# A change to a kernel

A Trainium2 kernel in Tile. Each change is traced through the code before it is run; then its result is given, and at the end why.

## The inputs

From the reference program:

~~~python
D_MODEL = 1024
BATCH = 1
SEQ = 2048
DEPTH = 1
DEC_BATCH = 1
DEC_SEQ = 64
PAST_LEN = 4096
CHUNK = 64
Q_BLOCK = 128
H_A = 4
DK_A = 64
DV_A = 2 * DK_A
W_A = H_A * DV_A
H_B = 4
DK_B = 128
DV_B = 128
W_B = H_B * DV_B
QK_A = H_A * 2 * DK_A
QK_B = H_B * DK_B
W_IN = 2 * QK_A + 2 * W_A + 2 * QK_B + 2 * W_B + 2 * D_MODEL
EPS = 1e-6
kernel_name = "hybrid_diffattn_retention_stream_step"
_drawn_inputs = setup_inputs
def setup_inputs(seed: int = 0) -> dict:
    key = jax.random.key(seed)
    ks = jax.random.split(key, 20)
    f32 = jnp.float32
    nrm = lambda k, shape: jax.random.normal(k, shape, f32)
    return {
        "x_prompt": nrm(ks[0], (BATCH, SEQ, D_MODEL)),
        "x_sample": nrm(ks[1], (DEC_BATCH, DEC_SEQ, D_MODEL)),
        "cache_k_diff": nrm(ks[2], (DEPTH, DEC_BATCH, PAST_LEN, H_A, 2, DK_A)),
        "cache_v_diff": nrm(ks[3], (DEPTH, DEC_BATCH, PAST_LEN, H_A, DV_A)),
        "state_ret": nrm(ks[4], (DEPTH, DEC_BATCH, H_B, DK_B, DV_B)),
        "norm_g": 1.0 + 0.02 * nrm(ks[5], (DEPTH, D_MODEL)),
        "w_in": nrm(ks[6], (DEPTH, D_MODEL, W_IN)) * D_MODEL ** -0.5,
        "b_gate": 0.01 * nrm(ks[7], (DEPTH, 2, D_MODEL)),
        "qn_g": 1.0 + 0.02 * nrm(ks[8], (DEPTH, DK_A)),
        "kn_g": 1.0 + 0.02 * nrm(ks[9], (DEPTH, DK_A)),
        "lam_q1": 0.1 * nrm(ks[10], (DEPTH, DK_A)),
        "lam_k1": 0.1 * nrm(ks[11], (DEPTH, DK_A)),
        "lam_q2": 0.1 * nrm(ks[12], (DEPTH, DK_A)),
        "lam_k2": 0.1 * nrm(ks[13], (DEPTH, DK_A)),
        "subln_g": 1.0 + 0.02 * nrm(ks[14], (DEPTH, DV_A)),
        "w_o_diff": nrm(ks[15], (DEPTH, W_A, D_MODEL)) * W_A ** -0.5,
        "w_o_ret": nrm(ks[16], (DEPTH, W_B, D_MODEL)) * W_B ** -0.5,
        "w_out": nrm(ks[17], (DEPTH, D_MODEL, D_MODEL)) * D_MODEL ** -0.5,
    }
def setup_inputs(seed=0):
    import zlib
    import numpy as np
    out = dict(_drawn_inputs(seed))
    spreads = {}
    factors = {'b_gate': 8.0, 'qn_g': 8.0, 'lam_q1': 8.0, 'lam_q2': 3.18, 'subln_g': 8.0}
    for name, (base, spread) in spreads.items():
        noise = np.random.default_rng([zlib.crc32(name.encode()), seed]).standard_normal(out[name].shape)
        drawn = base * np.exp(spread * noise) if base else spread * noise
        out[name] = __import__('jax').numpy.asarray(drawn.astype(out[name].dtype))
    for name, factor in factors.items():
        out[name] = (out[name] * factor).astype(out[name].dtype)
    return out
~~~

## The kernel

This version passes the check below. Parts that the changes do not touch are left out, as marked.

~~~python
from contextlib import ExitStack
import numpy as np
import concourse.bass as bass
import concourse.tile as tile
from concourse import mybir
F32 = mybir.dt.float32
F32R = mybir.dt.float32r
F16 = mybir.dt.float16
AF = mybir.ActivationFunctionType
ALU = mybir.AluOpType
AX = mybir.AxisListType
PSUM = bass.MemoryType.PSUM
T = 2048
NS = 64
TT = T + NS
D = 1024
KC = 8
PAST = 4096
EPS = 1e-6
SLOPES = [2.0 ** -2, 2.0 ** -4, 2.0 ** -6, 2.0 ** -8]
GAMMA = [1.0 - 2.0 ** (-5.0 - h) for h in range(4)]
KB_SCALE = 128.0 ** -0.5
GW = 264
FARW = 1920
NEAR0 = 384
ROWS = 8
BUFS = {"raw": 2, "sq": 1, "thi": 2, "tlo": 2, "ev": 2, "q": 2, "K": 4, "V": 4, "ath": 2, "atl": 2,
        "ws": 4, "w": 12, "r_o": 1, "r_sq": 1, "r_y": 1, "state": 2,
        "mm": 2, "s": 2, "at": 2, "pv": 1, "tp": 1,
        "oz": 9, "og": 17, "gt": 6, "m": 18, "xt": 2, "yt": 2}
LAT = 250.0
DMA_LAT = 2600.0
QUANT = 6
XFLY = 5
class Res:
    def __init__(self, n):
        self.free = [0.0] * n
class Task:
    def __init__(self, gen, prio, seq):
        self.gen, self.prio, self.seq, self.wake = gen, prio, seq, 0.0
class Hybrid:
    def __init__(self, tc, ins, outs):
        self.tc = tc
        self.nc = tc.nc
        self.i = ins
        self.o = outs
        self.pe = self.act = self.dve = self.pool = self.dma = 0.0
        self.tasks = []
        self.seq = 0
        self.res = {k: Res(n) for k, n in BUFS.items()}
        self.res["row"] = Res(ROWS)
        self.live = {"z": 0, "w": 0, "r": 0}
        self.done = set()
    def spawn(self, gen, prio, zone=None):
        if zone:
            gen = self.counted(gen, zone)
            self.live[zone] += 1
        self.seq += 1
        self.tasks.append(Task(gen, prio, self.seq))
    def counted(self, gen, zone):
        yield from gen
        self.live[zone] -= 1
    def loop(self):
        while self.tasks:
            self.tasks.sort(key=lambda t: (t.prio, t.seq))
            best = None
            for t in self.tasks:
                if t.wake() if callable(t.wake) else t.wake <= self.pe:
                    best = t
                    break
            if best is None:
                self.pe = min(t.wake for t in self.tasks if not callable(t.wake))
                continue
# ... lines 74 to 78 left out
    def take(self, tag, k=1):
        r = self.res[tag]
        if len(r.free) < k:
            yield lambda: len(r.free) >= k
        r.free.sort()
        t = r.free[k - 1]
        del r.free[:k]
        if t > self.pe:
            yield t
    def has(self, *tags):
        return all(self.res[t].free for t in tags)
    def give(self, tag, t, k=1):
        self.res[tag].free += [t] * k
    def P(self, cycles):
        self.pe += cycles / 2.4 + 2.5
        return self.pe + LAT
    def A(self, n, ready=0.0, extra=0.0):
        self.act = max(self.act, ready) + 0.9 * n + 60 + extra
        return self.act + LAT
    def V(self, n, ready=0.0, rate=1.05):
        self.dve = max(self.dve, ready) + rate * n + 65
        return self.dve + LAT
    def G(self, n, ready=0.0):
        self.pool = max(self.pool, ready) + 2.4 * n + 100
        return self.pool + LAT
    def ld(self, dst, src, nbytes=0):
        self.nc.sync.dma_start(dst, src)
        self.dma = max(self.dma, self.pe) + nbytes / 300.0
        return self.dma + DMA_LAT
    st = ld
    def psum(self, tag):
        return self.pp.tile([128, 512], F32, tag=tag, name=tag, bufs=BUFS[tag])
    def sb(self, pool, shape, tag, name=None, dt=F32):
        return pool.tile(shape, dt, tag=tag, name=name or tag, bufs=BUFS.get(tag) or ROWS)
    def row(self, name="row"):
        return self.ap.tile([128, 1024], F32, tag="row", name=name, bufs=ROWS)
# ... lines 115 to 129 left out
    def consts(self):
        nc, i = self.nc, self.i
        cp = self.cp
        def c(name, shape, dt=F32):
            return cp.tile(shape, dt, tag=name, name=name)
        yield 2000
        self.ones = c("ones", [128, 128])
        nc.vector.memset(self.ones, 1.0 / 128.0)
        self.epst = c("epst", [128, 1])
        nc.vector.memset(self.epst, EPS)
        self.fold = c("fold", [128, 64])
        self.ld(self.fold, i["c_fold"])
        self.rzeta = c("rzeta", [128, 8])
        self.ld(self.rzeta, i["c_rzeta"])
        self.qscale = c("qscale", [128, 8])
        for h in range(4):
            nc.vector.memset(self.qscale[:, 2 * h:2 * h + 2], 0.125 / SLOPES[h])
        self.gq = c("gq", [128, 1])
        qn = i["qn_g"].rearrange("o d -> d o")
        self.ld(self.gq[0:64, :], qn)
        self.ld(self.gq[64:128, :], qn)
        self.gk = c("gk", [128, 64])
        self.ld(self.gk, i["kn_g"][0].partition_broadcast(128))
        self.bg = c("bg", [128, 2, 8])
        self.ld(self.bg, i["b_gate"][0].rearrange("a (c p) -> p a c", p=128))
        self.gsub = c("gsub", [128, 1])
        self.ld(self.gsub, i["subln_g"].rearrange("o d -> d o"))
        nc.vector.tensor_scalar_mul(self.gsub, self.gsub, 0.8)
        lam4 = self.row("lam4")[:, :256].rearrange("p (a d) -> p a d", a=4)
        for j, n in enumerate(["lam_q1", "lam_k1", "lam_q2", "lam_k2"]):
            self.ld(lam4[:, j, :], i[n][0].partition_broadcast(128))
        ls = c("ls", [128, 2])
        lj = self.row("lj")[:, :64]
        for j in range(2):
            nc.vector.tensor_tensor_reduce(
                out=lj, in0=lam4[:, 2 * j, :], in1=lam4[:, 2 * j + 1, :], scale=1.0,
                scalar=0.0, op0=ALU.mult, op1=ALU.add, accum_out=ls[:, j:j + 1])
        le = c("le", [128, 2])
        nc.scalar.activation(le, ls, AF.Exp)
        lam = c("lam", [128, 1])
        nc.vector.tensor_sub(lam, le[:, 0:1], le[:, 1:2])
        nc.vector.tensor_scalar_add(lam, lam, 0.2)
        self.nlam = c("nlam", [128, 1])
        nc.vector.tensor_scalar_mul(self.nlam, lam, -1.0)
        self.lsam = c("lsam", [128, 1])
        nc.vector.memset(self.lsam[0:64, :], 1.0)
        nc.vector.tensor_copy(self.lsam[64:128, :], self.nlam[64:128, :])
    def rsqrt_small(self, ms, n, ready, mul=None):
        nc = self.nc
        sp = self.sp
        r = ms.shape[0]
        y = sp.tile([128, 8], F32, tag="sm_y", name="sm_y")[:r, :n]
        t = sp.tile([128, 8], F32, tag="sm_t", name="sm_t")[:r, :n]
        nc.scalar.activation(y, ms, AF.Ln)
        nc.scalar.activation(y, y, AF.Exp, scale=-0.5)
        self.A(n, ready)
        yield self.A(n)
        nc.vector.tensor_mul(t, y, y)
        nc.vector.tensor_mul(t, t, ms)
        nc.vector.tensor_scalar(t, t, -0.5, 1.5, op0=ALU.mult, op1=ALU.add)
        if mul is not None:
            nc.vector.tensor_mul(y, y, mul)
            self.V(n)
        nc.vector.tensor_mul(y, y, t)
        for _ in range(4):
            self.tr = self.V(n, self.act)
        return y
    def xtiles(self, half):
        i = self.i
        t = [(i["x_prompt"][0, 1024 * half + 128 * j:1024 * half + 128 * j + 128, :], 128,
              j // 4, (j % 4) * 128) for j in range(8)]
        if half == 0:
            t.append((i["x_sample"][0], 64, 1, 512))
        return t
    def x_alloc(self, seg):
        xp = self.xp
        n = (512, 576)[seg]
        self.xh[seg] = xp.tile([128, KC, n], F32R, tag=f"xh{seg}", name=f"xh{seg}")
        self.xl[seg] = xp.tile([128, KC, n], F32R, tag=f"xl{seg}", name=f"xl{seg}")
    def x_prep(self, half):
        nc = self.nc
        self.xq = []
        self.xfly = 0
        yield from self.take("row", 2)
        gn = self.row("gn")
        jk = self.row("xjk")
        self.ld(gn, self.i["norm_g"][0].partition_broadcast(128), 1 << 19)
        tiles = self.xtiles(half)
        left = [len(tiles)]
        for j, (src, r, seg, col) in enumerate(tiles):
            yield lambda: self.xfly < XFLY
            self.xfly += 1
            yield from self.take("row")
            xt = self.row("xt")[:r]
            self.xq.append(None)
            self.spawn(self.x_norm(j, xt, jk, gn, self.ld(xt, src, 4096 * r), r, seg, col, left), 1, "w")
        yield lambda: left[0] == 0
        self.give("row", self.pool + LAT, 2)
    def x_norm(self, j, xt, jk, gn, t, r, seg, col, left):
        nc = self.nc
        yield t
        ss = self.sp.tile([128, 1], F32, tag="x_ss", name="x_ss")[:r]
        nc.scalar.activation(jk[:r], xt, AF.Square, accum_out=ss)
        yield self.A(1024, self.pe, 100)
        nc.vector.tensor_scalar(ss, ss, 1.0 / D, EPS, op0=ALU.mult, op1=ALU.add)
        t = self.V(1, self.act)
        yield t
        rs = yield from self.rsqrt_small(ss, 1, t)
        t = self.tr
        yield t
        nc.vector.tensor_scalar_mul(xt, xt, rs)
        t = self.V(512, t)
        yield t
        nc.gpsimd.tensor_mul(xt, xt, gn[:r])
        self.xq[j] = (xt, self.G(1024, t), r, seg, col)
        left[0] -= 1
    def x_tile(self, j):
        nc = self.nc
        yield lambda: len(self.xq) > j and self.xq[j] is not None
        xt, t, r, seg, col = self.xq[j]
        yield t
        for q in range(2):
            tag = "tp" if q == 0 else "pv"
            yield from self.take(tag)
            tp = self.psum(tag)
            for c in range(4):
                nc.tensor.transpose(tp[:, c * r:(c + 1) * r],
                                    xt[:, (4 * q + c) * 128:(4 * q + c + 1) * 128],
                                    self.ident[:r, :r])
                t = self.P(256)
            pv = tp[:, :4 * r].rearrange("p (c t) -> p c t", c=4)
            hi = self.xh[seg][:, 4 * q:4 * q + 4, col:col + r]
            lo = self.xl[seg][:, 4 * q:4 * q + 4, col:col + r]
            nc.scalar.copy(hi, pv)
            nc.vector.tensor_sub(lo, pv, hi.bitcast(F32))
            t2 = self.V(4 * r, self.A(4 * r, t))
            self.give(tag, t2)
        self.give("row", t)
        self.xfly -= 1
        self.xt_ready.append(t2)
    def x_tiles(self, n):
        for j in range(n):
            if j == 0 or j == 4:
                yield lambda: self.seg_free[j // 4] is not None
                yield self.seg_free[j // 4]
                self.seg_free[j // 4] = None
                self.x_alloc(j // 4)
            yield from self.x_tile(j)
    def w_prep(self, c0):
        nc = self.nc
        for q in range(4):
            yield from self.take("ws")
            st = self.sb(self.wp, [128, 2, 256], "ws")
            t = self.ld(st, self.i["w_in"][0, 256 * q:256 * q + 256, c0:c0 + 256]
                        .rearrange("(c p) n -> p c n", p=128), 1 << 18)
            yield from self.take("w", 2)
            if t > self.pe:
                yield t
            h = self.sb(self.wp, [128, 2, 256], "w", "wh", F32R)
            l = self.sb(self.wp, [128, 2, 256], "w", "wl", F32R)
            nc.scalar.copy(h, st)
            t = self.A(512, self.pe)
            if self.wn < 4:
# ... lines 293 to 295 left out
            else:
                nc.gpsimd.tensor_sub(l, st, h.bitcast(F32))
                t = self.G(512, t)
            self.wn += 1
            self.give("ws", t)
            self.wq.append((h, l, t))
    def w_loader(self):
        self.wn = 0
        for half in range(2):
            for c0 in self.order[half]:
                yield from self.w_prep(c0)
    def w_unit(self, us, c):
        if len(us) <= c // 2:
            yield lambda: len(self.wq) > 0
            us.append(self.wq.pop(0))
        u = us[c // 2]
        if u[2] > self.pe:
            yield u[2]
        return u[0][:, c % 2], u[1][:, c % 2]
    def mm_group(self, ps, n, us, wsl, x, wfirst, last):
        nc = self.nc
        seg, xsl = x
        for c in range(KC):
            a, b = yield from self.w_unit(us, c)
            a, b = a[:, wsl], b[:, wsl]
            xh, xl = self.xh[seg][:, c, xsl], self.xl[seg][:, c, xsl]
            ops = ((a, xh), (a, xl), (b, xh)) if wfirst else ((xh, a), (xh, b), (xl, a))
            for i, (p, q) in enumerate(ops):
                nc.tensor.matmul(ps, p, q, start=c == 0 and i == 0, stop=c == KC - 1 and i == 2)
                self.P(n)
            if c % 2:
                if last:
                    self.give("w", self.pe + LAT, 2)
                if c < KC - 1:
                    yield self.pe
    def natural(self, half, fin, fresh=False):
        us = []
        tiles = self.xtiles(half)
        for j, (src, r, seg, col) in enumerate(tiles):
            if fresh:
                yield lambda: len(self.xt_ready) > j
                yield self.xt_ready[j]
            yield from self.take("mm")
            ps = self.psum("mm")[:r, :256]
            yield from self.mm_group(ps, 256, us, slice(0, 256), (seg, slice(col, col + r)), False,
                                     j == len(tiles) - 1)
            t0 = 1024 * half + 128 * j if j < 8 else T
            self.spawn(fin(ps, r, t0, self.pe + LAT), 0, "w")
            yield self.pe
    def fin_qk(self, which, g):
        nc = self.nc
        ep = self.ep
        def fin(ps, r, t0, t):
            yield from self.take("raw")
            yield from self.take("sq")
            raw = self.sb(ep, [128, 256], "raw")[:r]
            sq = self.sb(ep, [128, 256], "sq")[:r]
            ms = self.sp.tile([128, 8], F32, tag="ms", name="ms")[:r, :4]
            nc.scalar.copy(raw, ps)
            nc.scalar.activation(sq, ps, AF.Square)
            self.A(256, t)
            t = self.A(256, t)
            self.give("mm", t)
            yield t
            nc.vector.tensor_reduce(ms, sq.rearrange("p (g d) -> p g d", d=64),
                                    axis=AX.X, op=ALU.add)
            nc.vector.tensor_scalar(ms, ms, 1.0 / 64, EPS, op0=ALU.mult, op1=ALU.add)
            t = self.V(256, t)
            self.give("sq", t)
            t = self.V(4)
            yield t
            qs = self.qscale[:r, 4 * g:4 * g + 4] if which == "q" else None
            rs = yield from self.rsqrt_small(ms, 4, t, qs)
            raw3 = raw.rearrange("p (g d) -> p g d", d=64)
            nc.vector.tensor_mul(raw3, raw3, rs.unsqueeze(2).to_broadcast([r, 4, 64]))
            t = self.V(256)
            ts = 0
            if which == "k":
                nc.vector.tensor_mul(raw3, raw3,
                                     self.gk[:r].unsqueeze(1).to_broadcast([r, 4, 64]))
                t = self.V(256)
                yield t
# ... lines 378 to 382 left out
            yield t
            yield from self.take("tp")
            tp = self.psum("tp")
            for h in range(2):
                nc.tensor.transpose(tp[:, h * r:(h + 1) * r], raw[:, h * 128:(h + 1) * 128],
                                    self.ident[:r, :r])
                t = self.P(256)
            self.give("raw", max(t, ts))
            yield from self.take("thi")
            yield from self.take("tlo")
            hi = self.sb(ep, [128, 256], "thi", dt=F32R)[:, :2 * r]
            lo = self.sb(ep, [128, 256], "tlo", dt=F32R)[:, :2 * r]
            pt = tp[:, :2 * r]
            if which == "q":
                nc.scalar.activation(hi, pt, AF.Identity, scale=self.gq)
                nc.vector.scalar_tensor_tensor(out=lo, in0=pt, scalar=self.gq, in1=hi.bitcast(F32),
                                               op0=ALU.mult, op1=ALU.subtract)
                dst = self.qT
            else:
                nc.scalar.copy(hi, pt)
                nc.vector.tensor_sub(lo, pt, hi.bitcast(F32))
                dst = self.kT
            t1 = self.A(256, t, 90)
            t2 = self.V(256, t1)
            self.give("tp", t2)
            for d, s, tag, w in zip(dst, (hi, lo), ("thi", "tlo"), (t1, t2)):
                if w > self.pe:
                    yield w
# ... lines 411 to 413 left out
    def fin_va(self, g):
        nc = self.nc
        ep = self.ep
        def fin(ps, r, t0, t):
# ... lines 418 to 420 left out
            raw = self.sb(ep, [128, 256], "raw")[:r]
            hi = self.sb(ep, [128, 256], "thi", dt=F32R)[:r]
            lo = self.sb(ep, [128, 256], "tlo", dt=F32R)[:r]
            nc.scalar.copy(hi, ps)
            t1 = self.A(256, t)
            nc.scalar.copy(raw, ps)
            t2 = self.A(256, t)
            nc.vector.tensor_sub(lo, ps, hi.bitcast(F32))
            t3 = self.V(256, t1)
            self.give("mm", max(t2, t3))
            if t0 < T:
                dst = self.o["v_prompt"][0, 0, t0:t0 + r, 2 * g:2 * g + 2]
# ... lines 433 to 435 left out
            gsl = slice(256 * g, 256 * g + 256)
            self.give("thi", self.st(self.vN[0][t0:t0 + r, gsl], hi.bitcast(F32), 1 << 17))
            yield t2
            td = self.st(dst.rearrange("t h e -> t (h e)"), raw, 1 << 17)
            if t0 == T:
                td = self.st(self.vsN[:, gsl], raw, 1 << 16)
            self.give("raw", td)
            yield t3
            self.give("tlo", self.st(self.vN[1][t0:t0 + r, gsl], lo.bitcast(F32), 1 << 17))
        return fin
    def fin_vb(self, g):
        nc = self.nc
        ep = self.ep
        def fin(ps, r, t0, t):
            yield from self.take("raw")
            raw = self.sb(ep, [128, 256], "raw")[:r]
            nc.scalar.copy(raw, ps)
            t = self.A(256, t)
            self.give("mm", t)
            yield t
            self.give("raw", self.st(self.vbN[t0:t0 + r, 256 * g:256 * g + 256], raw, 1 << 17))
        return fin
    def transposed(self, half, dst, d0, scale=None, grouped=True, final=False):
        us = []
        groups = [(0, 0, 512), (1, 0, 256), (1, 256, 320)] if half == 0 else [(0, 0, 512), (1, 0, 512)]
        for ct in range(2):
            for k, (seg, col, n) in enumerate(groups):
                yield from self.take("mm")
                ps = self.psum("mm")[:, :n]
                last = ct == 1 and k == len(groups) - 1
                yield from self.mm_group(ps, n, us, slice(128 * ct, 128 * ct + 128),
                                         (seg, slice(col, col + n)), True, last)
                t0 = 1024 * half + 512 * seg + col
                self.spawn(self.fin_t(ps, n, dst[d0 + ct], t0, scale, grouped, self.pe + LAT), 0, "w")
                if final and ct == 1 and (k == 0 or last):
                    self.seg_free[seg] = self.pe + LAT
                yield self.pe
    def fin_t(self, ps, n, dst, t0, scale, grouped, t):
        nc = self.nc
        yield from self.take("ev")
        ev = self.sb(self.ep, [128, 512], "ev")[:, :n]
        if scale is None:
            nc.scalar.copy(ev, ps)
        else:
            nc.scalar.mul(ev, ps, scale)
        t = self.A(n, t)
        self.give("mm", t)
        yield t
        self.give("ev", self.put(dst, ev, t0, n, grouped))
# ... lines 485 to 499 left out
    def rms_t(self, ps, n, gain, t, tag, tmp=None):
        nc = self.nc
        if tmp is None:
            for k in ("r_o", "r_sq", "r_y"):
                yield from self.take(k)
            tmp = [self.sb(self.tp_, [128, 256], k)[:, :n] for k in ("r_o", "r_sq", "r_y")]
            own = True
        else:
            own = False
        o, sq, y = tmp
        nc.scalar.activation(sq, ps, AF.Square)
        t1 = self.A(n, t)
        nc.scalar.copy(o, ps)
        t2 = self.A(n, t)
        self.give(tag, t2)
        yield t1
        yield from self.take("tp")
        mb = self.psum("tp")[:, :n]
        nc.tensor.matmul(mb, self.ones, sq, start=True, stop=True)
        t = self.P(4 * n)
        yield t
# ... lines 521 to 547 left out
    def attn_tables(self):
        ap = self.ap
        self.dfar = ap.tile([128, FARW], F16, tag="dfar", name="dfar", bufs=1)
        self.ld(self.dfar, self.i["c_dfar"], 1 << 19)
        self.dnear = ap.tile([128, 512], F32, tag="dnear", name="dnear", bufs=1)
        self.ld(self.dnear, self.i["c_dnear"], 1 << 18)
# ... lines 554 to 563 left out
                k = self.sb(ap, [128, 1024], "K", dt=F32R)
# ... lines 565 to 572 left out
                v = self.sb(ap, [128, 8, 128], "V", dt=F32R)
# ... lines 574 to 577 left out
    def load_q(self, h, p):
        t0 = 256 * p
        yield from self.take("q")
        q = self.sb(self.ap, [128, 3, 256], "q", dt=F32R)
        qh = self.qT[0][h, :, t0:t0 + 256].rearrange("(c d) t -> d c t", c=2)
        self.ld(q[0:64, 0:2].bitcast(F32), qh, 1 << 17)
        self.ld(q[64:128, 0:2].bitcast(F32), qh, 1 << 17)
        t = self.ld(q[:, 2].bitcast(F32), self.qT[1][h, :, t0:t0 + 256], 1 << 17)
        self.qs.append((q, t))
    def q_loader(self, half):
        for h in range(4):
            yield from self.head_in(half, h)
            for p in range(4 * half, 4 * half + 4):
                yield from self.load_q(h, p)
    def head_in(self, half, h):
        k = f"kqv{h // 2}{half}"
        yield lambda: k in self.done
        yield self.marks[k] + 9000
    def h_loader(self, half):
        for h in range(4):
            yield from self.head_in(half, h)
            yield from self.load_head(half, h)
    def chunks(self, nk):
        n = nk // 128
        if n <= 4:
            return [(0, nk)]
        if n > 8:
            m = [(0, 512), (512, 512)]
            return m + [(1024 + a, b) for a, b in self.chunks(nk - 1024)]
        last = 4 if n != 5 else 3
        return [(0, nk - 128 * last), (nk - 128 * last, 128 * last)]
# ... lines 609 to 622 left out
    def qk_block(self, h, p, b, ks, q, pair):
        nc = self.nc
        sp = self.sp
# ... lines 626 to 630 left out
        for c in range(2):
            yield from self.take("row", nu)
            units = [self.row() for _ in range(nu)]
            accs = sp.tile([128, 8], F32, tag="a_acc", name="a_acc")
# ... lines 635 to 657 left out
            if len(ch) > 1:
                mx = sp.tile([128, 1], F32, tag="a_mx", name="a_mx")
# ... lines 660 to 666 left out
    def softmax(self, st, nk, b, pair):
        nc = self.nc
        sp = self.sp
        ls = []
        rows = []
        for units, mx, t in st:
            us = [u[:, :min(1024, nk - 1024 * k)] for k, u in enumerate(units)]
            rows.append(us)
            lp = sp.tile([128, 2], F32, tag="a_lp", name="a_lp")
# ... lines 676 to 682 left out
        w = sp.tile([128, 2], F32, tag="a_w", name="a_w")
        for c in range(2):
            lsum = ls[c][:, 0:1]
            if len(rows[0]) > 1:
                lsum = sp.tile([128, 1], F32, tag="a_ls", name="a_ls")
# ... lines 688 to 706 left out
    def at_pv(self, h, p, vs, tv, pair, last_pair):
# ... lines 708 to 713 left out
        pv = self.psum("pv")[:, :256]
        nkt = 2 * p + 2
        done = [0.0]
        def mms(segs, ah, al, t2):
            if t2 > self.pe:
                yield t2
# ... lines 720 to 771 left out
    def sample_attn(self):
        nc = self.nc
        ap, sp = self.ap, self.sp
# ... lines 775 to 781 left out
        for h in range(4):
# ... lines 783 to 795 left out
            tail = sp.tile([128, 64], F32, tag="s_tail", name="s_tail", bufs=2)
            accs = sp.tile([128, 16], F32, tag="s_acc", name="s_acc")
# ... lines 798 to 855 left out
            mx = sp.tile([128, 9], F32, tag="s_mx", name="s_mx")
# ... lines 857 to 862 left out
            lp = sp.tile([128, 16], F32, tag="s_lp", name="s_lp")
# ... lines 864 to 888 left out
                kn = self.sb(self.ap, [128, 4, 128], "K", "kn")
# ... lines 890 to 895 left out
                vc = self.sb(self.ap, [128, 4, 128], "V", "vc")
# ... lines 897 to 903 left out
    def sample_pv(self, h, units, tail, te, lp, oall):
        nc = self.nc
        ap, sp = self.ap, self.sp
        yield te[-1]
        w = sp.tile([128, 1], F32, tag="s_w", name="s_w")
# ... lines 909 to 911 left out
        for _ in range(3):
            tw = self.V(9)
        yield from self.take("pv")
        pv = self.psum("pv")[:, :128]
        done = [0.0]
        def mms(m, nt, r, a, tag, t):
            yield lambda: len(self.vcs) > 0
            vc, t2 = self.vcs.pop(0)
            yield max(t, t2)
            for k in range(nt):
                nc.tensor.matmul(pv, a[:r, 128 * k:128 * k + 128], vc[:r, k, :],
                                 start=m == 0 and k == 0, stop=m == 8)
                done[0] = self.P(512)
            self.give(tag, done[0])
            self.give("V", done[0])
            yield self.pe
# ... lines 928 to 962 left out
    def ret_tables(self):
        u = self.row("rtab")
        self.rmask = u[:, 0:512].rearrange("p (h t) -> p h t", h=4)
        self.rxi = u[:, 512:1024].rearrange("p (h t) -> p h t", h=4)
        self.ld(self.rmask, self.i["c_rmask"], 1 << 18)
        self.t_rt = self.ld(self.rxi, self.i["c_rxi"], 1 << 18)
# ... lines 969 to 974 left out
        def v3(u, k):
            return u[:, 512 * k:512 * k + 4 * r].rearrange("p (h t) -> p h t", h=4)
# ... lines 977 to 1057 left out
    def ret_some(self, b0, n):
        yield from self.take("row")
        self.ret_tables()
        self.ret_at = 0
        for k in range(n):
            yield lambda: self.live["r"] < 2
            self.spawn(self.ret_block(k, 128 * (b0 + k), 128, b0 + k == 0), 3, "r")
        yield lambda: self.live["r"] == 0
        self.give("row", self.dve + LAT)
    def ret_sample(self):
# ... lines 1068 to 1079 left out
        self.state, self.t_state = None, 0.0
    def split_load(self, stp, tag, h, l, src, n, slot):
        for q in range(4):
            sl = slice(256 * q, 256 * q + 256)
            yield from self.take(tag)
            s = self.sb(stp, [128, GW], tag, "wst")[:, :256]
            t = self.ld(s, src[:, sl], 1 << 17)
            self.spawn(self.split_fin(tag, h[:, sl], l[:, sl], s, t, (n + q) % 3 == 0, slot), 2)
            yield self.pe
# ... lines 1089 to 1102 left out
    def load_wo(self):
        pool = self.z3
        self.wo = [[], []]
        for br, name in enumerate(("w_o_diff", "w_o_ret")):
            for kt in range(4):
                h = pool.tile([128, 1024], F32R, tag=f"{name}h{kt}", name=f"{name}h{kt}")
                l = pool.tile([128, 1024], F32R, tag=f"{name}l{kt}", name=f"{name}l{kt}")
                slot = []
                self.wo[br].append((h, l, slot))
                yield from self.split_load(pool, "oz", h, l, self.i[name][0, 128 * kt:128 * kt + 128, :], kt, slot)
    def load_wout(self):
        pool = self.z4
        for ct in range(8):
            h = pool.tile([128, 1024], F32R, tag=f"woh{ct}", name=f"woh{ct}")
            l = pool.tile([128, 1024], F32R, tag=f"wol{ct}", name=f"wol{ct}")
            slot = []
            self.wout.append((h, l, slot))
            yield from self.split_load(pool, "gt", h, l, self.i["w_out"][0, 128 * ct:128 * ct + 128, :], ct, slot)
# ... lines 1121 to 1203 left out
    def m_fin(self, g, ct, pss):
# ... lines 1205 to 1207 left out
        gs, tg = self.gts.pop(0)
        yield max(tg, pss[0][2])
        for br in range(2):
            ps, tag, t = pss[br]
# ... lines 1212 to 1215 left out
        yield t
        nc.gpsimd.tensor_add(gs[0], gs[0], gs[1])
        t = self.G(GW, t)
        yield from self.take("m", 2)
        h = self.sb(pb, [128, 256], "m", "mh", F32R)
        l = self.sb(pb, [128, 256], "m", "ml", F32R)
        yield t
        nc.scalar.copy(h, gs[0][:, :256])
        t1 = self.A(256, t)
        sh, sl = self.ms[0][:, ct, 8 * g:8 * g + 8], self.ms[1][:, ct, 8 * g:8 * g + 8]
        nc.vector.tensor_copy(sh, gs[0][:, 256:GW])
        nc.vector.tensor_sub(sl, gs[0][:, 256:GW], sh.bitcast(F32))
# ... lines 1228 to 1230 left out
        nc.vector.tensor_sub(l, gs[0][:, :256], h.bitcast(F32))
        t2 = self.V(256, t1)
        self.give("gt", t2, 2)
        self.mq[g].append((h, l, t2))
    def y_tile(self, g, sel, r, x, y):
        nc = self.nc
        pb = self.z4
        run = []
        for nh in range(2):
            nsl = slice(512 * nh, 512 * nh + 512)
            yield from self.take("xt")
            xt = self.sb(pb, [128, 512], "xt", "oxt")[:r]
            tx = self.ld(xt, x[:, nsl], 2048 * r)
            yield from self.take("at")
            run.append((nsl, xt, tx, self.psum("at")[:r]))
        for ct, nh in [(c, k) for k in range(2) for c in range(7)] + [(7, 0), (7, 1)]:
            nsl, xt, tx, ps = run[nh]
            yield lambda: len(self.wout) > ct and len(self.wout[ct][2]) == 4 and len(self.mq[g]) > ct
            h, l, t = self.mq[g][ct]
            if sel is None:
                h, l = self.ms[0][:, ct, :], self.ms[1][:, ct, :]
            else:
                h, l = sel(h), sel(l)
            wh, wl, tw = self.wout[ct]
            if max(t, *tw) > self.pe:
                yield max(t, *tw)
            nc.tensor.matmul(ps, h, wh[:, nsl], start=ct == 0, stop=False)
            nc.tensor.matmul(ps, h, wl[:, nsl], start=False, stop=False)
            nc.tensor.matmul(ps, l, wh[:, nsl], start=False, stop=ct == 7)
            for _ in range(3):
                t = self.P(512)
            yield self.pe
            if ct == 7:
                self.spawn(self.y_fin(ps, xt, y[:, nsl], r, max(t, tx)), 0)
    def y_fin(self, ps, xt, y, r, t):
        nc = self.nc
        yield from self.take("yt")
        yt = self.sb(self.z4, [128, 512], "yt", "oyt")[:r]
        yield t
        nc.vector.tensor_add(yt, ps, xt)
        t = self.V(512, t)
        self.give("at", t)
        self.give("xt", t)
        yield t
        self.give("yt", self.st(y, yt, 2048 * r))
    def out_stream(self):
        self.wout, self.gts = [], []
        self.mq = [[] for _ in range(8)]
        self.spawn(self.gate_prep(), 0)
        self.spawn(self.load_wout(), 2)
        for g in range(8):
            og = []
            for ct in range(8):
                yield from self.m_tile(g, ct, og)
            for tt in range(2):
                t0 = 256 * g + 128 * tt
                yield from self.y_tile(g, lambda h, tt=tt: h[:, 128 * tt:128 * tt + 128], 128,
                                       self.i["x_prompt"][0, t0:t0 + 128, :],
                                       self.o["y_prompt"][0, t0:t0 + 128, :])
            self.give("m", self.pe + LAT, 16)
        yield from self.y_tile(7, None, 64, self.i["x_sample"][0], self.o["y_sample"][0])
    def w_stream(self):
        self.wq = []
        qa, ka, va, za, qb, kb, vb, zb, ga, gb = range(0, 5120, 512)
        gb = 5120
        fva = [(va + 256 * g, lambda half, g=g, f=f: self.natural(half, self.fin_va(g), f))
               for g in range(2) for f in (True, False)]
        fva, fva0 = fva[1::2], fva[0]
        fk = [(ka + 256 * g, lambda half, g=g: self.natural(half, self.fin_qk("k", g))) for g in range(2)]
        fq = [(qa + 256 * g, lambda half, g=g: self.natural(half, self.fin_qk("q", g))) for g in range(2)]
        m0, m1 = (None, "kqv0"), (None, "kqv1")
        first = ORD(fva0, fva, fk, fq, m0, m1)
        seq = []
        for g in range(2):
            seq.append((vb + 256 * g, lambda half, g=g: self.natural(half, self.fin_vb(g))))
        for base, dst, n, sc in ((qb, self.qbT, 2, None), (kb, self.kbT, 2, KB_SCALE)):
            for g in range(n):
                seq.append((base + 256 * g, lambda half, dst=dst, g=g, sc=sc:
                            self.transposed(half, dst, 2 * g, sc, False)))
        seq.append((None, "ret"))
        for base, dst, n in ((za, self.zaT, 2), (zb, self.zbT, 2), (ga, self.gaT, 4), (gb, self.gbT, 4)):
            for g in range(n):
                fin = base == gb and g == n - 1
                seq.append((base + 256 * g, lambda half, dst=dst, g=g, fin=fin:
                            self.transposed(half, dst, 2 * g, final=fin)))
        seqs = [f + seq for f in first]
        self.order = [[c for c, _ in q if c is not None] for q in seqs]
        self.spawn(self.w_loader(), 0, "w")
        self.seg_free = [0.0, 0.0]
        self.xh, self.xl = [None, None], [None, None]
        self.xt_ready = []
        self.spawn(self.x_prep(0), 0, "w")
        self.spawn(self.x_tiles(9), 2, "w")
        for half in range(2):
            for k, (c0, f) in enumerate(seqs[half]):
                if c0 is None:
                    self.spawn(self.mark(f"{f}{half}"), 0)
                else:
                    yield from f(half)
                if half == 0 and k == len(seqs[0]) - 2:
                    self.spawn(self.x_prep(1), 1, "w")
                    self.xt_ready = []
                    self.spawn(self.x_tiles(8), 2, "w")
        yield lambda: self.live["w"] == 0
        self.z2.close()
        self.z4 = self.es.enter_context(self.tc.tile_pool(name="p3b", bufs=1))
        self.ms = [self.z4.tile([128, 8, 64], F32R, tag=f"ms{j}", name=f"ms{j}") for j in range(2)]
        self.spawn(self.out_stream(), 8)
    def mark(self, name):
        yield lambda: True
        self.done.add(name)
        self.marks[name] = self.pe
    def z_stream(self):
        for half in range(2):
            yield lambda: f"kqv0{half}" in self.done
            if half == 0:
                self.attn_tables()
            self.heads, self.qs = [], []
            self.spawn(self.h_loader(half), 0, "z")
            self.spawn(self.q_loader(half), 0, "z")
            for h in range(4):
                yield from self.attn_head(half, h)
                if half == 1 and h in RETB:
                    yield lambda: "ret1" in self.done
                    yield self.marks["ret1"] + 6000
                    yield from self.ret_some(*RETB[h])
            if half == 0:
                self.n_spv = 0
                yield from self.sample_attn()
                yield lambda: "ret0" in self.done
                yield self.marks["ret0"] + 6000
                yield from self.ret_sample()
                yield from self.ret_some(0, 8)
        yield self.t_state
        self.st(self.o["ret_prompt"][0, 0].rearrange("h d e -> d h e"),
                self.state.rearrange("p (h e) -> p h e", h=4), 1 << 18)
        yield lambda: self.live["z"] == 0
        self.z1.close()
        self.z3 = self.es.enter_context(self.tc.tile_pool(name="p3a", bufs=1, side="right"))
        self.ogs = []
        self.spawn(self.load_wo(), 3)
        yield lambda: self.live["w"] == 0 and hasattr(self, "z4")
        self.spawn(self.out_prep(), 1)
    def run(self):
        tc, nc = self.tc, self.nc
        es = self.es = ExitStack()
        self.scratch()
        self.cp = es.enter_context(tc.tile_pool(name="cp", bufs=1))
        self.pp = es.enter_context(tc.tile_pool(name="pp", bufs=2, space=PSUM))
        self.sp = es.enter_context(tc.tile_pool(name="small", bufs=6))
        z1 = self.z1 = ExitStack()
        z2 = self.z2 = ExitStack()
        self.ap = z1.enter_context(tc.tile_pool(name="att", bufs=ROWS, side="right"))
        self.tp_ = z1.enter_context(tc.tile_pool(name="tmp", bufs=1, side="right"))
        self.ep = z2.enter_context(tc.tile_pool(name="evac", bufs=2))
        self.wp = z2.enter_context(tc.tile_pool(name="wts", bufs=2))
        self.xp = z2.enter_context(tc.tile_pool(name="xT", bufs=1))
        nc.scalar.preload_act_table_set("natural_log_exp_and_others")
        self.marks = {}
        ET = mybir.EngineType
        with tc.manual_schedule(engines=MANUAL(ET)):
            self.ident = self.cp.tile([128, 128], F32, tag="ident", name="ident")
            self.ld(self.ident, self.i["c_ident"])
            self.spawn(self.consts(), 0)
            self.spawn(self.w_stream(), 9)
            self.spawn(self.z_stream(), 4)
            self.loop()
        es.close()
def MANUAL(ET):
    return {ET.PE, ET.Activation, ET.DVE}
TLS = False
RETB = {2: (8, 4), 3: (12, 4)}
def ORD(va0, va, k, q, m0, m1):
    return ([va0, va[1], k[0], k[1], q[0], m0, q[1], m1],
            [va0, k[0], q[0], m0, va[1], k[1], q[1], m1])
def const_arrays():
    c = {}
    c["c_ident"] = np.eye(128, dtype=np.float32)
    c["c_fold"] = np.concatenate([np.eye(64), np.eye(64)]).astype(np.float32)
    q = np.arange(128)[:, None]
    jf = np.arange(FARW)[None, :] - FARW
    c["c_dfar"] = (-(q - jf)).astype(np.float16)
    jn = np.arange(512)[None, :] - NEAR0
    c["c_dnear"] = np.where(jn // 64 > q // 64, -1.0e30, -np.abs(q - jn)).astype(np.float32)
    qs = (np.arange(128) % 64)[:, None]
    c["c_sbase"] = (-(512 + qs - np.arange(512)[None, :])).astype(np.float32)
    c["c_sself"] = (-np.abs(qs - np.arange(64)[None, :])).astype(np.float32)
    lg = np.log(np.array(GAMMA))
    s = np.arange(128)[:, None, None]
    t = np.arange(128)[None, None, :]
    m = np.exp(np.abs(s - t) * lg[None, :, None]) * (s // 64 <= t // 64)
    c["c_rmask"] = m.astype(np.float32)
    c["c_rxi"] = np.broadcast_to(np.exp((t + 1.0) * lg[None, :, None]), (128, 4, 128)).astype(np.float32)
    p = np.arange(128)[:, None]
    z = np.zeros((128, 8))
    z[:, :4] = np.exp((127.0 - p) * lg[None, :])
    z[:64, 4:] = np.exp((63.0 - p[:64]) * lg[None, :])
    c["c_rzeta"] = z.astype(np.float32)
    return c
_INS = ["x_prompt", "x_sample", "cache_k_diff", "cache_v_diff", "state_ret", "norm_g", "w_in", "b_gate",
        "qn_g", "kn_g", "lam_q1", "lam_k1", "lam_q2", "lam_k2", "subln_g", "w_o_diff", "w_o_ret", "w_out"]
_OUTS = [("y_prompt", (1, T, D)), ("y_sample", (1, NS, D)), ("k_prompt", (1, 1, T, 4, 2, 64)),
         ("v_prompt", (1, 1, T, 4, 128)), ("ret_prompt", (1, 1, 4, 128, 128)),
         ("k_sample", (1, 1, NS, 4, 2, 64)), ("v_sample", (1, 1, NS, 4, 128)),
         ("ret_sample", (1, 1, 4, 128, 128))]
def kernel(**inputs):
    import concourse.bacc as _bacc
    from concourse.bass_utils import run_bass_kernel_spmd as _run
    nc = _bacc.Bacc("TRN2", target_bir_lowering=False, num_devices=1)
    arrays, ins, outs = {}, {}, {}
    given = {n: np.ascontiguousarray(inputs[n]) for n in _INS}
    given.update(const_arrays())
    for n, a in given.items():
        arrays[f"in_{n}_dram"] = a
        ins[n] = nc.dram_tensor(f"in_{n}_dram", a.shape, mybir.dt.from_np(a.dtype), kind="ExternalInput").ap()
    for n, shape in _OUTS:
        outs[n] = nc.dram_tensor(f"out_{n}_dram", shape, F32, kind="ExternalOutput").ap()
    with tile.TileContext(nc, schedule_with_timeline_sim=TLS) as tc:
        Hybrid(tc, ins, outs).run()
    r = _run(nc, [arrays], core_ids=[0])
    return tuple(r.results[0][f"out_{n}_dram"] for n, _ in _OUTS)
~~~

## The check

Each version is built for the chip and then run in the instruction-level simulator with its race detector on. The run must end, and the outputs must be finite and agree with the reference within bounds. A version can fail by a data race, a semaphore race, a deadlock, NaN or inf, wrong values, a read of memory that it has not written, or a refusal by the build. The simulator fills memory that was never written with NaN and refuses most reads of bytes that still belong to an earlier tile. Tile gives a tile its slot at its first write; tiles of one tag take their slots in the order in which the code first writes them, while other ready work may be reordered; a deadlock over slots is found when the kernel is built. The race detector takes semaphore waits and drains, with what follows from them, as order. Queue order serves between TensorE's matmuls and transposes, except in the row-tile case below; on another engine it does not order a compute instruction's write after an earlier compute instruction's read, whatever the distance. It also counts as data races, when nothing orders them, two engines on one PSUM bank and 32-partition quadrant, reads included; two matmuls from different row tiles of one tiling mode into one bank and quadrant; and two Pool instructions in which different Q7 cores both read or both write the same 16 partitions, the cores being counted from each operand's start partition. A wait on an engine's compute instruction covers its earlier compute instructions. Most reads of SBUF or PSUM bytes last written under another tensor's name are refused, padding included.

## Change 1, to the kernel above

~~~diff
--- before.py
+++ after.py
@@ -31,7 +31,7 @@
 LAT = 250.0
 DMA_LAT = 2600.0
 QUANT = 6
-XFLY = 5
+XFLY = 4
 class Res:
     def __init__(self, n):
         self.free = [0.0] * n
@@ -155,11 +155,11 @@
         self.gsub = c("gsub", [128, 1])
         self.ld(self.gsub, i["subln_g"].rearrange("o d -> d o"))
         nc.vector.tensor_scalar_mul(self.gsub, self.gsub, 0.8)
-        lam4 = self.row("lam4")[:, :256].rearrange("p (a d) -> p a d", a=4)
+        lam4 = self.sb(self.ap, [128, 1024], "K", "lam4")[:, :256].rearrange("p (a d) -> p a d", a=4)
         for j, n in enumerate(["lam_q1", "lam_k1", "lam_q2", "lam_k2"]):
             self.ld(lam4[:, j, :], i[n][0].partition_broadcast(128))
         ls = c("ls", [128, 2])
-        lj = self.row("lj")[:, :64]
+        lj = self.sb(self.ap, [128, 1024], "K", "lj")[:, :64]
         for j in range(2):
             nc.vector.tensor_tensor_reduce(
                 out=lj, in0=lam4[:, 2 * j, :], in1=lam4[:, 2 * j + 1, :], scale=1.0,
@@ -174,7 +174,7 @@
         self.lsam = c("lsam", [128, 1])
         nc.vector.memset(self.lsam[0:64, :], 1.0)
         nc.vector.tensor_copy(self.lsam[64:128, :], self.nlam[64:128, :])
-    def rsqrt_small(self, ms, n, ready, mul=None):
+    def rsqrt_small(self, ms, n, ready, mul=None, out=None):
         nc = self.nc
         sp = self.sp
         r = ms.shape[0]
@@ -190,16 +190,19 @@
         if mul is not None:
             nc.vector.tensor_mul(y, y, mul)
             self.V(n)
-        nc.vector.tensor_mul(y, y, t)
+        nc.vector.tensor_mul(y if out is None else out, y, t)
         for _ in range(4):
             self.tr = self.V(n, self.act)
         return y
     def xtiles(self, half):
         i = self.i
-        t = [(i["x_prompt"][0, 1024 * half + 128 * j:1024 * half + 128 * j + 128, :], 128,
-              j // 4, (j % 4) * 128) for j in range(8)]
+        xT = i["x_prompt_T"].rearrange("(c p) t -> p c t", p=128)
+        t = []
+        for j in range(8):
+            t0 = 1024 * half + 128 * j
+            t.append((i["x_prompt"][0, t0:t0 + 128, :], xT[:, :, t0:t0 + 128], 128, j // 4, (j % 4) * 128))
         if half == 0:
-            t.append((i["x_sample"][0], 64, 1, 512))
+            t.append((i["x_sample"][0], i["x_sample_T"].rearrange("(c p) t -> p c t", p=128), 64, 1, 512))
         return t
     def x_alloc(self, seg):
         xp = self.xp
@@ -207,64 +210,53 @@
         self.xh[seg] = xp.tile([128, KC, n], F32R, tag=f"xh{seg}", name=f"xh{seg}")
         self.xl[seg] = xp.tile([128, KC, n], F32R, tag=f"xl{seg}", name=f"xl{seg}")
     def x_prep(self, half):
-        nc = self.nc
         self.xq = []
         self.xfly = 0
-        yield from self.take("row", 2)
-        gn = self.row("gn")
-        jk = self.row("xjk")
-        self.ld(gn, self.i["norm_g"][0].partition_broadcast(128), 1 << 19)
-        tiles = self.xtiles(half)
-        left = [len(tiles)]
-        for j, (src, r, seg, col) in enumerate(tiles):
+        for j, (src, srcT, r, seg, col) in enumerate(self.xtiles(half)):
             yield lambda: self.xfly < XFLY
             self.xfly += 1
-            yield from self.take("row")
+            yield from self.take("row", 2)
             xt = self.row("xt")[:r]
+            xT = self.row("xT")[:, :8 * r].rearrange("p (c t) -> p c t", c=8)
             self.xq.append(None)
-            self.spawn(self.x_norm(j, xt, jk, gn, self.ld(xt, src, 4096 * r), r, seg, col, left), 1, "w")
-        yield lambda: left[0] == 0
-        self.give("row", self.pool + LAT, 2)
-    def x_norm(self, j, xt, jk, gn, t, r, seg, col, left):
+            t = self.ld(xt, src, 4096 * r)
+            self.spawn(self.x_norm(j, xt, xT, t, self.ld(xT, srcT, 4096 * r), r, seg, col), 1, "w")
+    def x_norm(self, j, xt, xT, t, tT, r, seg, col):
         nc = self.nc
         yield t
         ss = self.sp.tile([128, 1], F32, tag="x_ss", name="x_ss")[:r]
-        nc.scalar.activation(jk[:r], xt, AF.Square, accum_out=ss)
-        yield self.A(1024, self.pe, 100)
+        nc.scalar.activation(xt, xt, AF.Square, accum_out=ss)
+        t = self.A(1024, self.pe, 100)
+        self.give("row", t)
+        yield t
         nc.vector.tensor_scalar(ss, ss, 1.0 / D, EPS, op0=ALU.mult, op1=ALU.add)
         t = self.V(1, self.act)
         yield t
-        rs = yield from self.rsqrt_small(ss, 1, t)
+        rs = self.sp.tile([128, 1], F32, tag="x_rs", name="x_rs")[:r]
+        yield from self.rsqrt_small(ss, 1, t, out=rs)
         t = self.tr
-        yield t
-        nc.vector.tensor_scalar_mul(xt, xt, rs)
-        t = self.V(512, t)
-        yield t
-        nc.gpsimd.tensor_mul(xt, xt, gn[:r])
-        self.xq[j] = (xt, self.G(1024, t), r, seg, col)
-        left[0] -= 1
+        yield tT
+        nc.gpsimd.tensor_mul(xT, xT, self.gT.unsqueeze(2).to_broadcast([128, 8, r]))
+        self.xq[j] = (xT, rs, t, self.G(8 * r, tT), r, seg, col)
     def x_tile(self, j):
         nc = self.nc
         yield lambda: len(self.xq) > j and self.xq[j] is not None
-        xt, t, r, seg, col = self.xq[j]
-        yield t
-        for q in range(2):
-            tag = "tp" if q == 0 else "pv"
-            yield from self.take(tag)
-            tp = self.psum(tag)
-            for c in range(4):
-                nc.tensor.transpose(tp[:, c * r:(c + 1) * r],
-                                    xt[:, (4 * q + c) * 128:(4 * q + c + 1) * 128],
-                                    self.ident[:r, :r])
-                t = self.P(256)
-            pv = tp[:, :4 * r].rearrange("p (c t) -> p c t", c=4)
-            hi = self.xh[seg][:, 4 * q:4 * q + 4, col:col + r]
-            lo = self.xl[seg][:, 4 * q:4 * q + 4, col:col + r]
-            nc.scalar.copy(hi, pv)
-            nc.vector.tensor_sub(lo, pv, hi.bitcast(F32))
-            t2 = self.V(4 * r, self.A(4 * r, t))
-            self.give(tag, t2)
-        self.give("row", t)
+        xT, rs, t, tg, r, seg, col = self.xq[j]
+        yield t
+        yield from self.take("tp")
+        rb = self.psum("tp")[:, :r]
+        nc.tensor.matmul(rb, rs.to_broadcast([r, 128]), self.ident[:r, :r], start=True, stop=True)
+        t = self.P(4 * r)
+        yield max(t, tg)
+        hi = self.xh[seg][:, :, col:col + r]
+        lo = self.xl[seg][:, :, col:col + r]
+        nc.vector.tensor_mul(xT, rb.unsqueeze(1).to_broadcast([128, 8, r]), xT)
+        t = self.V(8 * r, max(t, tg))
+        self.give("tp", t)
+        nc.scalar.copy(hi, xT)
+        nc.vector.tensor_sub(lo, xT, hi.bitcast(F32))
+        t2 = self.V(8 * r, self.A(8 * r, t))
+        self.give("row", t2)
         self.xfly -= 1
         self.xt_ready.append(t2)
     def x_tiles(self, n):
@@ -331,7 +323,7 @@
     def natural(self, half, fin, fresh=False):
         us = []
         tiles = self.xtiles(half)
-        for j, (src, r, seg, col) in enumerate(tiles):
+        for j, (_, _, r, seg, col) in enumerate(tiles):
             if fresh:
                 yield lambda: len(self.xt_ready) > j
                 yield self.xt_ready[j]
@@ -1391,6 +1383,8 @@
         with tc.manual_schedule(engines=MANUAL(ET)):
             self.ident = self.cp.tile([128, 128], F32, tag="ident", name="ident")
             self.ld(self.ident, self.i["c_ident"])
+            self.gT = self.cp.tile([128, 8], F32, tag="gT", name="gT")
+            self.ld(self.gT, self.i["norm_g"][0].rearrange("(c p) -> p c", p=128))
             self.spawn(self.consts(), 0)
             self.spawn(self.w_stream(), 9)
             self.spawn(self.z_stream(), 4)
@@ -1439,6 +1433,8 @@
     nc = _bacc.Bacc("TRN2", target_bir_lowering=False, num_devices=1)
     arrays, ins, outs = {}, {}, {}
     given = {n: np.ascontiguousarray(inputs[n]) for n in _INS}
+    given["x_prompt_T"] = np.ascontiguousarray(given["x_prompt"][0].T)
+    given["x_sample_T"] = np.ascontiguousarray(given["x_sample"][0].T)
     given.update(const_arrays())
     for n, a in given.items():
         arrays[f"in_{n}_dram"] = a
~~~

### Trace

1. The hunks in order.
 - `XFLY` goes from 5 to 4.
 - `lam4` and `lj` move from tag "row" (8 slots) to tag "K" (4 slots) of pool "att".
 - `rsqrt_small` gains `out`, the target of its last multiply.
 - `xtiles` returns 6-tuples with a view of the transposed input.
 - `x_prep` drops `gn` and `jk` and takes two rows per tile, `xt` and `xT`.
 - `x_norm` squares `xt` in place, frees it, writes `rs` (new tag "x_rs", pool "small", 6 slots), and multiplies `xT` by `gT` on Pool.
 - `x_tile` replaces eight transposes through "tp"/"pv" by one matmul into "tp", a DVE multiply, an ACT copy and a DVE subtract.
 - `natural` unpacks six fields.
 - `run` adds `gT`, [128, 8]. `kernel` adds `x_prompt_T` [1024, 2048] and `x_sample_T` [1024, 64].

2. Constants. `lam4` is `self.sb(self.ap, [128, 1024], "K", "lam4")`: 4096 bytes, the size of the F32R `k` tiles under the tag, with bufs 4. Pool "att" is opened in `run` before `consts` is spawned. Columns 0:256 are written by four DMAs of 64 columns, and only those are read. `lj` is written and never read. Could these uncounted tiles upset the token count of "K"? `consts` wakes at 2000 with priority 0; `load_head` is reached only after a `kqv` mark plus 9000. The two tiles' last users come in `consts` before any later K tile, and those users need nothing of K. The slots are released without a cycle.

3. Host arrays and shapes. The new keys enter `given` before the loop that fills `arrays` and `ins`, so `i["x_prompt_T"]` exists. `rearrange("(c p) t -> p c t", p=128)` gives [128, 8, 2048]; j=0 slices t 0:128, j=7 of half 1 slices 1920:2048, and the sample is [128, 8, 64]. Destination `xT` is `row[:, :8 * r]`: 1024 columns, or 512 for the sample. Partitions stay in dim 0, and later dims step inside the row. Both callers of `xtiles` in the printed lines unpack six fields.

4. Row tokens. A trip takes 2. `x_norm` gives one straight after the Square, the last access to `xt`; `x_tile` gives the other after `lo`'s subtract, the last access to `xT`. For j=0..3 at most 8 tokens are out, exactly `ROWS`; j=4 waits for `self.xfly < XFLY`. After the squares run, 4 `xT` remain. Each `give` follows the last reader in emission order, so a reused slot's release is always earlier in the program. The removed `give("row", self.pool + LAT, 2)` matched the removed take of `gn` and `jk`; the books balance at 18 taken and 18 given for half 0, and 16 and 16 for half 1.

5. Can x hold rows while attention holds others, each waiting on the other? In half 1, four `xT` rows may wait for `seg_free[0]`, which the final `transposed` sets; that path uses "mm", "w" and "ev". Tile 4 waits for `seg_free[1]`, set by the same call's last group. Once its rows are taken, x needs only "tp" of the tags that `take` counts. The take of two is atomic: `del r.free[:k]` runs only after `len(r.free) >= k`. The row use of `qk_block`, `sample_attn` and `ret_block` is partly left out; nothing printed makes x depend on rows that they hold in a cycle.

6. Reset across halves. `x_prep(1)` sets `self.xq = []` at its first step; priority 1 runs it before `x_tiles(8)` at priority 2. All nine tiles of half 0 have been consumed by the earlier fresh `natural`, which waits for `len(self.xt_ready) > j`, so no old `x_norm` can write into the new list. Each `xq.append(None)` precedes its spawn.

7. Lifetime of `rs`. It is written in `x_norm` and read by the matmul of `x_tile`, perhaps much later. With `xfly` at most 4, four live `rs` fit 6 slots. Had the result stayed in `sm_y`, which `fin_qk` also rotates, the wait could be long; `out=rs` puts it under its own tag. `y` and `t` are dead after the last multiply. All of `rs[:r]` is written: `ms`, `y` and `t` are [r, 1] too. The `fin_qk` call passes no `out` and keeps its old target.

8. The matmul. `rs.to_broadcast([r, 128])` is stationary with K=r, M=128; `ident[:r, :r]` is moving with N=r. The result is sum over k of rs[k]·I[k, n] = rs[n] on every partition m. Both operands are F32, it is one group with `start=True, stop=True`, and the output of 512 bytes lies in one bank. The Trainium skill says a matmul computes lhsT.T @ rhs and must target one bank; 128 or 64 columns fit. The zero step lies in the free dimension, not dim 0. No written limit against a zero step on fp32 weights is known to this trace, which leaves a small risk.

9. PSUM neighbours. "tp" has one slot. After the take, x_tile yields `max(t, tg)` while holding it; what is pending is Pool's multiply, which needs only `xT` and `gT`. Other takers of "tp" wait for `give("tp", t)`, issued after the DVE multiply, its only reader. Tile orders the next writer of the bank after that reader. The sample's K=64 matmul shares the bank with K=128 ones only across a slot release.

10. The elementwise chain. Is Pool legal here? `xT` and `gT` are both SBUF, so the no-PSUM rule holds. All operands start at partition 0, so each Q7 core stays on its own 16 partitions. `gT` is written by DMA before any use and read as [128, 8, r]; column c, partition p holds norm_g[128c+p], matching `xT`. DVE then takes one PSUM input (`rb` repeated over c) and one SBUF input, with output exactly over `xT`; the Trainium skill allows at most one PSUM tensor input, and there is one. ACT copies to `hi`, DVE subtracts. Pool→DVE→ACT→DVE are true dependences through tiles, for which Tile emits waits.

11. The in-place Square. ACT reads and writes the same elements of `xt`, and `accum_out=ss` takes the row sum. `xT` comes from a separate DMA, so destroying `xt` harms nothing. The residual addition in `y_tile` loads `x` from DRAM anew.

12. Values. `xT·g·rs` equals the old `x·rs·g` up to rounding. `hi` is its F32R rounding and `lo` the remainder, at the same columns `col:col + r` for all eight chunks. Half 0 covers segment 1's 576 columns by j=4..8; half 1 covers 0:512, and its groups read only 512.

13. Space. New per partition: six small `x_rs` slots and one `gT`, some 224 bytes at 32-byte padding. Removed tiles shared rotating slots, so nothing shrinks. The total cannot be formed, since `at_pv`, `sample_attn` and others are left out; the pools are full enough to leave some doubt.

14. Weighing. No fault followed from the printed lines. The riskiest new access is the late read of `rs` by the matmul, closed by `yield lambda: self.xfly < XFLY` with 4 against 6 slots; next is the eight-row peak, closed by the `give` after the Square. Residual doubt rests on space and on the zero-step weights. The forecast is a pass.

Verdict before the run: it passes the check (chance of passing: 83 in 100).

### Result

The version passed the check. It also gave the right result on a Trainium2 chip.

## Why change 1 passed

A near version deadlocked:

~~~text
DeadlockException: Deadlock detected!
Tile lam4_147 (needed by I-148, InstDMACopy from kernel.py::105) is waiting for a slot of tag 'row' of pool 'att' (bufs=8); all of that tag's slots are held by xT_107, xT_111, xT_115, xT_119, xt_106, xt_110, xt_114, xt_118.
Tile ws_371 (needed by I-372, InstDMACopy from kernel.py::105) is waiting for a slot of tag 'ws' (without tag= or offset=, a tile's tag is its name) of pool 'wts' (bufs=4); all of that tag's slots are held by ws_104, ws_170, ws_254, ws_325.
If the tiles on a line above must be live at the same time, raise bufs= for their tag or give some of them another tag.
[cut]
~~~

From that version to this one:

~~~diff
--- before.py
+++ after.py
@@ -156,9 +156,9 @@
         self.ld(self.gsub, i["subln_g"].rearrange("o d -> d o"))
         nc.vector.tensor_scalar_mul(self.gsub, self.gsub, 0.8)
-        lam4 = self.row("lam4")[:, :256].rearrange("p (a d) -> p a d", a=4)
+        lam4 = self.sb(self.ap, [128, 1024], "K", "lam4")[:, :256].rearrange("p (a d) -> p a d", a=4)
         for j, n in enumerate(["lam_q1", "lam_k1", "lam_q2", "lam_k2"]):
             self.ld(lam4[:, j, :], i[n][0].partition_broadcast(128))
         ls = c("ls", [128, 2])
-        lj = self.row("lj")[:, :64]
+        lj = self.sb(self.ap, [128, 1024], "K", "lj")[:, :64]
         for j in range(2):
             nc.vector.tensor_tensor_reduce(
~~~

The easiest place to break was the two uncounted tiles in `consts`. `take` never counts `lam4` or `lj`, while `x_prep` now takes two rows per tile: four `xt` plus four `xT` fill all `ROWS = 8`. The line `self.sb(self.ap, [128, 1024], "K", "lam4")` puts them in a tag of four slots. Printed K loads come only after `yield self.marks[k] + 9000`, so both tiles fit at once.

The near version kept `self.row("lam4")`. Its message shows `lam4_147` waiting for 'row', with all eight slots held by four `xt` and four `xT`. The rule, from the message, is that a tile waits until a slot of its tag is free.

The cycle likely closes through the engines in `MANUAL`: `consts` emits its `tensor_tensor_reduce` and `Exp` before `x_norm`'s `Square`. `Exp` needs `lam4`, and `xt` needs the `Square`, behind `Exp` on ACT. The `ws` line is likely the same stall, since its copies run on ACT too.

In the earlier kernel, likely only `gn` and five `xt` were written before `lam4` and `lj`, which makes eight; `xjk` is first written by the later `Square`.

The trace in hindsight. Step 2 decided it by closing the K slots; step 4 counted "exactly `ROWS`", but neither said that a ninth row, `lam4`, would have hung, and step 14 ranked `rs` first instead. False: step 1, "`xtiles` returns 6-tuples" and "`natural` unpacks six fields", and step 3, "unpack six fields". The tuples hold five: `src`, `srcT`, `r`, `seg`, `col`; the conclusion that they match stands. The other counts hold: 18 and 16 tokens, 224 bytes, 576 columns. The build and chip run settle the doubts on space and on the zero-step `rs.to_broadcast([r, 128])`. Steps 5 and 13 leaned on left-out lines.

To carry over. When a change makes prefetched tiles fill every slot of a tag, list each tile of that tag allocated outside the kernel's own slot counting, and check whether its users stand ahead of the releasing instructions on an engine with fixed order.
